# RG-LRU, expert mixture, mLSTM, attention and feed-forward stages with layer norms

A Trainium2 kernel in Tile, and a series of changes to it. Each change is traced through the code, then its result is given.

The kernel runs eight residual stages over 256 tokens of width 1024, in the order given by `body`, with a layer norm after each. `Stream` loads weight chunks into the `sp` pool and supplies most stages with fp16 tiles from `hp` that each hold a high and a low part; `mm3` multiplies high and low parts in three matmuls, while the expert weights are used as raw fp32. `get`, `done` and `pump` decide when a chunk is prepared and when its slot may be taken again. Matmul results go to PSUM tiles of pool `pj` (four slots of one tag) and pool `po` (one slot for each tag), and are read out by the scalar and vector engines. Tile generates the semaphores and gives out the slots, and `run` opens `tc.manual_schedule()`, so the instructions of an engine stand in the order of the code.

## The inputs

The reference program's inputs, by name, type and shape:

~~~text
x: float32 [1, 256, 1024]
rec_w_in: float32 [1, 1024, 2560]
rec_conv_w: float32 [1, 4, 1280]
rec_conv_b: float32 [1, 1280]
rec_w_r: float32 [1, 16, 80, 80]
rec_b_r: float32 [1, 1280]
rec_w_i: float32 [1, 16, 80, 80]
rec_b_i: float32 [1, 1280]
rec_lambda: float32 [1, 1280]
rec_w_out: float32 [1, 1280, 1024]
att_w_qkv: float32 [0, 1024, 1536]
att_sinks: float32 [0, 16]
att_w_o: float32 [0, 1024, 1024]
moe_w_group: float32 [1, 1024, 4]
moe_b_group: float32 [1, 4]
moe_w_expert: float32 [1, 1024, 32]
moe_b_expert: float32 [1, 32]
moe_w1: float32 [1, 32, 1024, 512]
moe_w3: float32 [1, 32, 1024, 512]
moe_w2: float32 [1, 32, 512, 1024]
ln_g: float32 [1, 2, 1024]
ln_b: float32 [1, 2, 1024]
ffn_w_in_2: float32 [2, 2, 1024, 5632]
ffn_w_out_2: float32 [2, 2, 2816, 1024]
ln_g_2: float32 [2, 3, 1024]
ln_b_2: float32 [2, 3, 1024]
ml_w_in_2: float32 [1, 1024, 3088]
ml_gate_b_2: float32 [1, 16]
ml_norm_g_2: float32 [1, 1024]
ml_w_out_2: float32 [1, 1024, 1024]
at_w_in_2: float32 [1, 1024, 1536]
at_sink_2: float32 [1, 16]
at_w_out_2: float32 [1, 1024, 1024]
~~~

## The kernel

This version passes the check below. Parts that the changes do not touch are left out, as marked.

~~~python
import math
from contextlib import ExitStack
import numpy as np
import concourse.bass as bass
import concourse.tile as tile
from concourse import mybir
F32 = mybir.dt.float32
F16 = mybir.dt.float16
I32 = mybir.dt.int32
AF = mybir.ActivationFunctionType
OP = mybir.AluOpType
AX = mybir.AxisListType.X
P = 128
S = 256
D = 1024
KD = D // P
NT = S // P
D_RNN = 1280
CT = D_RNN // P
BW = 80
N_EXP = 32
CAP = 32
D_EXP = 512
D_FF = 2816
NF = D_FF // P
H = 4
DV = 256
NQ = 16
HD = 64
EPS = 1e-5
ALPHA1 = 2.0 ** 0.25
ALPHA2 = 4.0 ** 0.25
WIN = 128
BIG = 1e30
SW = 256.0
SX = 16.0
SH = 4.0
SY = 4.0
CE = 2048
RAW = 2
GATE_PAIRS = [[kt for kt in range(CT)
# ... lines 42 to 44 left out
N_PAIRS = sum(len(x) for x in GATE_PAIRS)
GATE_M_PER_CHUNK = 5
GATE_COLS = max(sum(len(x) for x in GATE_PAIRS[m:m + GATE_M_PER_CHUNK])
                for m in range(0, CT, GATE_M_PER_CHUNK)) * P
class Stream:
# ... lines 50 to 62 left out
    def add(self, ap, cols, kind, pool="s"):
        self.chunks.append((ap, cols, kind, pool))
        return len(self.chunks) - 1
    def _slot(self, pool, c, dtype):
        live = self.live[pool]
        while live and live[0][1]:
            live.pop(0)
        if len(live) >= self.cap[pool]:
            return None
        live.append([c, False])
        if pool == "s":
            return self.spool.tile([P, CE], F32, tag="w", name=f"ws{c}")
        if dtype == F32:
            return self.hpool.tile([P, CE], F32, tag="wp", name=f"wm{c}")
        return self.hpool.tile([P, 2, CE], F16, tag="wp", name=f"wp{c}")
    def _free(self, pool, c):
        for e in self.live[pool]:
            if e[0] == c:
                e[1] = True
# ... lines 82 to 97 left out
    def give(self, name, ap):
        self.given[name] = ap
        self.loads()
# ... lines 101 to 126 left out
    def pump(self, n=1):
        self.loads()
        if not self.hold:
            for _ in range(n):
                if self.prep_at >= self.limit or not self.prep_one():
                    break
        self.loads()
    def get(self, c):
        while self.prep_at <= c:
            if not self.prep_one():
                raise RuntimeError(f"chunk {c} cannot be had")
        self.loads()
        if self.chunks[c][2] == "raw":
            return self.stage[c]
        return self.pair[c]
    def done(self, c):
        if self.chunks[c][2] == "raw":
            self.stage.pop(c, None)
            if self.chunks[c][3] in self.cap:
                self._free(self.chunks[c][3], c)
        else:
            self.pair.pop(c, None)
            self._free("h", c)
class Build:
    def __init__(self, tc, ins, out, ns=7, nh=7, stages=None):
        self.tc, self.nc, self.i, self.out = tc, tc.nc, ins, out
        self.ns, self.nh = ns, nh
        self.stages = stages
    def mm3(self, ps, w, x, first, last, swap=False):
        mm = self.nc.tensor.matmul
        wh, wl = w
        xh, xl = x
        a = ((wh, xh), (wl, xh), (wh, xl))
        for n, (l, r) in enumerate(a):
            mm(ps, l, r, start=first and n == 0, stop=last and n == 2)
    def run(self):
        with ExitStack() as ctx:
            tc, nc = self.tc, self.nc
            ctx.enter_context(tc.manual_schedule())
            self.cp = ctx.enter_context(tc.tile_pool(name="cp", bufs=1))
            self.act = ctx.enter_context(tc.tile_pool(name="act", bufs=1))
            sp = ctx.enter_context(tc.tile_pool(name="sp", bufs=self.ns))
            hp = ctx.enter_context(tc.tile_pool(name="hp", bufs=self.nh))
            self.pj = ctx.enter_context(tc.tile_pool(name="pj", bufs=4, space=bass.MemoryType.PSUM))
            self.po = ctx.enter_context(tc.tile_pool(name="po", bufs=1, space=bass.MemoryType.PSUM))
# ... lines 172 to 175 left out
    def bank(self, name):
        return self.pj.tile([P, 512], F32, tag="pj", name=name)
# ... lines 178 to 180 left out
        def seq(key, ap, kind):
            self.c[key] = [st.add(ap[n], ap.shape[-1], kind) for n in range(ap.shape[0])]
# ... lines 183 to 215 left out
    def const_tile(self, shape, dtype, name):
        return self.cp.tile(shape, dtype, name=name)
    def consts(self):
# ... lines 219 to 236 left out
        self.xa = self.act.tile([P, NT, D], F32, name="xa")
        nc.scalar.dma_start(self.xa, i["x_tok"])
        self.xhl = self.act.tile([P, CE], F32, name="xhl")
        xhl = self.xhl.bitcast(F16).rearrange("p (a k s) -> p a k s", a=2, k=KD)
        self.xh, self.xl = xhl[:, 0], xhl[:, 1]
        self.rr = self.act.tile([P, NT, D], F32, name="rr")
    def ln_rows(self, n):
        t = self.act.tile([P, 2, D], F32, tag="lnr", name=f"lnr{n}")
        self.nc.gpsimd.dma_start(t, self.i["ln_row"][n:n + 1].to_broadcast([P, 2, D]))
        self.lnr = t
    def rstd(self, out, var, eps):
        nc = self.nc
        nc.gpsimd.tensor_scalar_add(out, var, eps)
        nc.gpsimd.tensor_tensor(out, out, self.mhalf.to_broadcast(list(out.shape)), op=OP.pow)
    def ln_a(self, n, tt, src, rc):
        nc = self.nc
        r = self.rr[:, tt]
        mv = self.ln_stats(n, tt, r, [
            lambda h=h: nc.vector.scalar_tensor_tensor(r[:, h * 512:(h + 1) * 512], self.xa[:, tt, h * 512:(h + 1) * 512],
                                                       rc, src[h], op0=OP.mult, op1=OP.add) for h in range(2)])
        return r, mv
    def ln_stats(self, n, tt, r, make):
        nc = self.nc
        stt = self.act.tile([P, 2, 6], F32, tag="bst", bufs=2, name=f"bst{n}_{tt}")
        mv = self.act.tile([P, 3], F32, tag="mv", bufs=2, name=f"mv{n}_{tt}")
        for m in make:
            m()
        for h in range(2):
            nc.vector.bn_stats(stt[:, h], r[:, h * 512:(h + 1) * 512])
        nc.vector.bn_aggr(mv[:, 0:2], stt)
        return mv
    def ln_z(self, z, r, mv, eps):
        self.rstd(mv[:, 2:3], mv[:, 1:2], eps)
        for h in range(2):
            s = slice(h * 512, (h + 1) * 512)
            self.nc.vector.tensor_scalar(z[:, s], r[:, s], mv[:, 0:1], mv[:, 2:3], op0=OP.subtract, op1=OP.mult)
        return z
    def ln_t(self, n, tt, z, split=True, defer=False):
        nc = self.nc
        tab = self.lns if split else self.lnc
        xs = self.act.tile([P, KD, P], F32, tag="xs", bufs=2, name=f"xs{n}_{tt}")
        t0 = tt * P
        ps = [self.po.tile([P, 512], F32, tag=f"po{tt}{h}", name=f"lt{n}_{tt}{h}") for h in range(2)]
        def high(h):
            ks = slice(4 * h, 4 * h + 4)
            nc.scalar.activation(self.xh[:, ks, t0:t0 + P], xs[:, ks, :], AF.Copy)
        for h in range(2):
            for k in range(4):
                kk = 4 * h + k
                nc.tensor.transpose(ps[h][:, k * P:(k + 1) * P], z[:, kk * P:(kk + 1) * P], self.ident)
        for h in range(2):
            for k in range(4):
                kk = 4 * h + k
                src, g, b = ps[h][:, k * P:(k + 1) * P], tab[:, 0, n, kk:kk + 1], tab[:, 1, n, kk:kk + 1]
                if k == 3 or defer and k == 1:
                    nc.scalar.activation(xs[:, kk, :], src, AF.Identity, scale=g, bias=b)
                else:
                    nc.vector.tensor_scalar(xs[:, kk, :], src, g, b, op0=OP.mult, op1=OP.add)
            if split and not defer:
                high(h)
        def lows():
            for h in range(2):
                ks = slice(4 * h, 4 * h + 4)
                nc.vector.tensor_tensor(self.xl[:, ks, t0:t0 + P], xs[:, ks, :], self.xh[:, ks, t0:t0 + P],
                                        op=OP.subtract)
        def both():
            high(0)
            high(1)
            lows()
        if defer:
            return xs, both
        if split:
            lows()
        return xs
    def ln_x(self, tt, z):
        nc = self.nc
        nc.gpsimd.tensor_tensor(self.xa[:, tt], z, self.lnr[:, 0], op=OP.mult)
        nc.gpsimd.tensor_tensor(self.xa[:, tt], self.xa[:, tt], self.lnr[:, 1], op=OP.add)
    def ln_final(self, tt, r, mv, eps):
        nc = self.nc
        self.rstd(mv[:, 2:3], mv[:, 1:2], eps)
        sl = [slice(h * 512, h * 512 + 512) for h in range(2)]
        for s in sl:
            nc.vector.scalar_tensor_tensor(r[:, s], r[:, s], mv[:, 0:1], self.lnr[:, 0, s], op0=OP.subtract, op1=OP.mult)
        for n, s in enumerate(sl):
            nc.vector.scalar_tensor_tensor(r[:, s], r[:, s], mv[:, 2:3], self.lnr[:, 1, s], op0=OP.mult, op1=OP.add)
            (nc.sync, nc.scalar)[n].dma_start(self.out[tt * P:(tt + 1) * P, s], r[:, s])
    def x3(self, k, ts=slice(0, S)):
        return self.xh[:, k, ts], self.xl[:, k, ts]
    def wpair(self, t, a, b):
        return t[:, 0, a:b], t[:, 1, a:b]
    def out_proj(self, n, key, yh, yl, nk, scale, alpha, fill, split=True, final=False, order=None, hooks={}):
# ... lines 329 to 331 left out
        po = [[self.po.tile([P, 512], F32, tag=f"po{t}{h}", name=f"po{n}_{t}{h}") for h in range(2)] for t in range(2)]
        used = {}
        def step(t, k):
# ... lines 335 to 337 left out
            for h in range(2):
                self.mm3(po[t][h], (yh[:, k, t * P:(t + 1) * P], yl[:, k, t * P:(t + 1) * P]),
                         self.wpair(w, o + h * 512, o + h * 512 + 512), k == 0, k == nk - 1)
            used[c] = used.get(c, 0) + 1
            if used[c] == 4:
                st.done(c)
            if t == 0 or used[c] == 4:
                st.pump(2)
        rc, eps = alpha * scale, EPS * scale * scale
        if order is None:
            order = [(0, k) for k in range(lead)]
# ... lines 349 to 382 left out
    def rglru(self):
        nc, st, i = self.nc, self.st, self.i
        with ExitStack() as ctx:
            wk = ctx.enter_context(self.tc.tile_pool(name="rg", bufs=2))
            xc = wk.tile([P, CT, S], F32, bufs=1, name="xc")
            aa = wk.tile([P, CT, S], F32, bufs=1, name="aa")
            vv = wk.tile([P, CT, S], F32, bufs=1, name="vv")
            mm_ = wk.tile([P, CT, S], F32, bufs=1, name="mm_")
# ... lines 391 to 415 left out
            g = wk.tile([P, 6, CT], F32, bufs=1, name="rgp")
# ... lines 417 to 424 left out
            xrp = [wk.tile([P, S + 4], F32, bufs=1, name=f"xrp{n}") for n in range(3)]
# ... lines 426 to 429 left out
            def gate(m):
# ... lines 431 to 444 left out
                tr = wk.tile([P, S], F32, name=f"tr{m}", tag="tr")
                ti = wk.tile([P, S], F32, name=f"ti{m}", tag="ti")
# ... lines 447 to 454 left out
            def conv(m, p):
                t = xrp[m % 3]
                nc.scalar.activation(t[:, 3:3 + S], p[:, :S], AF.Copy, scale=inv)
                x = xc[:, m]
                nc.vector.tensor_scalar(x, t[:, 0:S], rp[:, cw, m:m + 1], rp[:, cb, m:m + 1], op0=OP.mult, op1=OP.add)
                for k in range(1, 4):
                    nc.vector.scalar_tensor_tensor(x, t[:, k:k + S], rp[:, cw + k, m:m + 1], x, op0=OP.mult, op1=OP.add)
# ... lines 462 to 472 left out
            def gelu(m):
                gl[m] = wk.tile([P, S], F32, name=f"gl{m}", tag="tr")
                nc.scalar.activation(gl[m], ps.pop(m)[:, :S], AF.Gelu_apprx_tanh, scale=inv)
            yb = {}
            def mix(m):
                nc.vector.tensor_tensor(vv[:, m], vv[:, m], mm_[:, m], op=OP.mult)
                nc.vector.tensor_tensor_scan(vv[:, m], aa[:, m], vv[:, m], 0.0, op0=OP.mult, op1=OP.add)
                yb[m] = wk.tile([P, S], F32, name=f"yy{m}", tag="ti")
                nc.vector.scalar_tensor_tensor(yb[m], vv[:, m], 0.5 * SY, gl[m], op0=OP.mult, op1=OP.mult)
                nc.scalar.activation(yh[:, m], yb[m], AF.Copy)
            def low(m):
                nc.vector.tensor_tensor(yl[:, m], yb[m], yh[:, m], op=OP.subtract)
# ... lines 485 to 499 left out
            self.xs = {}
            def fill(tt, part, xs):
                self.xs[tt] = xs
                if part == 1:
                    return
                for k in range(KD):
                    nc.tensor.matmul(self.logits[:, tt * 36:tt * 36 + 36], xs[:, k], self.wr[:, k], start=k == 0,
                                     stop=k == KD - 1)
            self.wr = self.act.tile([P, KD, 36], F32, name="wr")
            nc.scalar.dma_start(self.wr, i["moe_r"])
            self.out_proj(0, "rec_out", yh, yl, CT, SY * SW, ALPHA1, fill, split=False)
    def softplus(self, pool, z, shape, name):
        nc = self.nc
        t = [pool.tile(shape, F32, bufs=1, name=f"{name}{n}") for n in range(4)]
        self.log1pexp(t, z)
        nc.vector.scalar_tensor_tensor(t[3], z, 0.0, t[2], op0=OP.max, op1=OP.add)
        return t[3]
    def log1pexp(self, t, z):
        nc = self.nc
        V = nc.vector
# ... lines 520 to 529 left out
    def router_consts(self):
        nc = self.nc
        V = nc.vector
        T = lambda shape, name: self.cp.tile(shape, F32, name=name)
# ... lines 534 to 547 left out
    def router(self, wk):
        nc = self.nc
        T = lambda shape, name: wk.tile(shape, F32, bufs=1, name=name)
        V = nc.vector
        jf, jm, ones = self.jf, self.jm, self.ones
        L = T([P, NT, 36], "L")
        V.tensor_tensor(L, self.logits[:, :72].rearrange("p (t n) -> p t n", t=NT),
                        self.rb[:, None, :].to_broadcast([P, NT, 36]), op=OP.add)
        G = L[:, :, 0:4]
# ... lines 557 to 567 left out
        M = T([P, 3, NT, 32], "M")
        X = T([P, NT, 32], "X")
# ... lines 570 to 587 left out
        R = p[:, 0:64].rearrange("p (t e) -> p t e", t=NT)
# ... lines 589 to 599 left out
        def gates():
            gg = T([P, NT, 1], "gg")
            V.tensor_reduce(gg, ge, axis=AX, op=OP.add)
            V.reciprocal(gg, gg)
            V.tensor_scalar(gt[:, :, 0:1], gt[:, :, 1:2], 1.0, None, op0=OP.add)
            V.reciprocal(gt[:, :, 0:1], gt[:, :, 0:1])
            V.tensor_tensor(gt[:, :, 0:1], gt[:, :, 0:1], gg, op=OP.mult)
            V.tensor_tensor(gt[:, :, 1:2], gt[:, :, 1:2], gt[:, :, 0:1], op=OP.mult)
        def spill():
# ... lines 609 to 618 left out
            flag = wk.tile([P, 1], I32, bufs=1, name="flag")
# ... lines 620 to 622 left out
    def moe(self, fill):
        nc, st, i = self.nc, self.st, self.i
        V = nc.vector
        with ExitStack() as ctx:
            wk = ctx.enter_context(self.tc.tile_pool(name="mo", bufs=2))
            flat = lambda t: t.rearrange("p a b -> p (a b)")
            acc = wk.tile([P, NT, D], F32, bufs=1, name="acc")
            yb = wk.tile([P, 2, D], F32, bufs=1, name="yb")
            hx = wk.tile([P, 4, D_EXP], F32, bufs=1, name="hx")
            slot, gt, gates, spill = self.router(wk)
            lnr = self.act.tile([P, 2, D], F32, tag="lnr", name="lnrw")
# ... lines 634 to 638 left out
            sq = wk.tile([P, nq, NT, 2], F32, bufs=1, name="sq")
# ... lines 640 to 642 left out
            def select(q):
                oh = wk.tile([P, NT, P], F32, name=f"oh{q}", tag="oh")
                og = wk.tile([P, NT, P], F32, name=f"og{q}", tag="og")
                t2 = wk.tile([P, NT, P], F32, name=f"ot{q}", tag="ot")
# ... lines 647 to 650 left out
                xg = wk.tile([P, KD, P], F32, name=f"xg{q}", tag="xg")
# ... lines 652 to 661 left out
                for t in range(NT):
                    V.tensor_scalar(og[:, t], og[:, t], gt[:, t, 0:1], None, op0=OP.mult)
                    V.scalar_tensor_tensor(og[:, t], t2[:, t], gt[:, t, 1:2], og[:, t], op0=OP.mult, op1=OP.add)
                p = self.bank(f"st{q}")
                for t in range(NT):
                    nc.tensor.transpose(p[:, t * P:(t + 1) * P], og[:, t], self.ident)
                sT = wk.tile([P, S], F32, name=f"sT{q}", tag="sT")
                nc.scalar.activation(sT, p[:, :S], AF.Copy)
                return xg, sT
            def quad_in(q, xg):
                hp = {}
                for m in ("w1", "w3"):
                    hp[m] = self.bank(f"h{m}{q}")
                for h in range(2):
                    for m in ("w1", "w3"):
                        ws = [st.get(self.c["moe"][q, m, h, e]) for e in range(4)]
                        for k in range(4):
                            for e in range(4):
                                r = slice(e * CAP, (e + 1) * CAP)
                                nc.tensor.matmul(hp[m][r, :], xg[:, 4 * h + k, r], ws[e][:, k * 512:(k + 1) * 512],
                                                 start=h == 0 and k == 0, stop=h == 1 and k == 3)
                        for e in range(4):
                            st.done(self.c["moe"][q, m, h, e])
# ... lines 685 to 689 left out
            def quad_t(q, hd):
                p = self.bank(f"ht{q}")
                for k in range(4):
                    nc.tensor.transpose(p[:, k * P:(k + 1) * P], hd[:, k * P:(k + 1) * P], self.ident)
                hT = hx[:, 2 + q % 2].rearrange("p (k s) -> p k s", k=4)
                nc.scalar.activation(hT, p.rearrange("p (k s) -> p k s", k=4), AF.Copy)
                return hT
            def quad_out(q, hT, sT):
                yp = [self.po.tile([P, 512], F32, tag=f"po0{n}", name=f"yp{q}_{n}") for n in range(2)]
                for h in range(2):
                    ws = [st.get(self.c["moe"][q, "w2", h, e]) for e in range(4)]
                    if q == nq - 1 and h == 1:
                        steps = [[(e, k) for e in (0, 1)] for k in (0, 1)] + [[(2, 0)], [(2, 1), (3, 0)], [(3, 1)]]
                    else:
                        steps = [[(e, k) for e in range(4)] for k in range(2)]
                    for step in steps:
                        for n in range(2):
                            for e, k in step:
                                r = slice(e * CAP, (e + 1) * CAP)
                                nc.tensor.matmul(yp[n][r, :], hT[:, 2 * h + k, r],
                                                 ws[e][:, k * D + n * 512:k * D + n * 512 + 512],
                                                 start=h == 0 and k == 0, stop=h == 1 and k == 1)
                    for e in range(4):
                        st.done(self.c["moe"][q, "w2", h, e])
                    st.loads()
                y = yb[:, q % 2]
                for n in range(2):
                    nc.scalar.activation(y[:, n * 512:(n + 1) * 512], yp[n], AF.Copy)
                return y
            def combine_mm(q, y, sT, t, n):
                if q == nq - 1 and t == 1:
                    c = self.bank(f"cb{q}_{t}{n}")
                else:
                    c = self.po.tile([P, 512], F32, tag=f"po1{n}", name=f"cb{q}_{t}{n}")
                nc.tensor.matmul(c, sT[:, t * P:(t + 1) * P], y[:, n * 512:(n + 1) * 512], start=True, stop=True)
                return c
            def combine_add(c, t, n):
                s = slice(n * 512, (n + 1) * 512)
                V.tensor_tensor(acc[:, t, s], acc[:, t, s], c, op=OP.add)
            def combine(q, y, sT):
                for t in range(NT):
                    for n in range(2):
                        combine_add(combine_mm(q, y, sT, t, n), t, n)
            nxt = select(0)
            prev = None
            for q in range(nq):
                xg, sT = nxt
                hd = quad_in(q, xg)
                if q + 1 < nq:
                    nxt = select(q + 1)
                if prev:
                    combine(*prev)
                hT = quad_t(q, hd)
                if q == nq - 1:
                    st.limit = len(st.chunks)
                prev = (q, quad_out(q, hT, sT), sT)
# ... lines 746 to 749 left out
                if q == 3:
                    self.ln_rows(1)
            st.hold = True
            c = {(t, n): combine_mm(*prev, t, n) for t in range(NT) for n in range(2)}
            stt = wk.tile([P, NT, 2, 6], F32, bufs=1, name="mst")
            mv = wk.tile([P, NT, 3], F32, bufs=1, name="mmv")
            def stat(t, n):
                combine_add(c[t, n], t, n)
                V.bn_stats(stt[:, t, n], acc[:, t, n * 512:(n + 1) * 512])
            def agg(t):
                V.bn_aggr(mv[:, t, 0:2], stt[:, t])
                self.rstd(mv[:, t, 2:3], mv[:, t, 1:2], EPS)
            def norm(t):
                for n in range(2):
                    s = slice(n * 512, (n + 1) * 512)
                    V.tensor_scalar(self.rr[:, t, s], acc[:, t, s], mv[:, t, 0:1], mv[:, t, 2:3], op0=OP.subtract,
                                    op1=OP.mult)
            stat(0, 0)
            stat(0, 1)
            agg(0)
            stat(1, 0)
            norm(0)
            xs0, split0 = self.ln_t(1, 0, self.rr[:, 0], defer=True)
            stat(1, 1)
            agg(1)
            norm(1)
            fill(0, 0, xs0)
            xs1, split1 = self.ln_t(1, 1, self.rr[:, 1], defer=True)
            for part in range(1, RAW):
                fill(0, part, xs0)
            for t in range(NT):
                self.ln_x(t, self.rr[:, t])
            split0()
            split1()
            for part in range(RAW):
                fill(1, part, xs1)
            st.hold = False
            st.pump(2)
    def overflow(self, wk, acc, hx, yb, gov, flag):
        nc, i = self.nc, self.i
        V = nc.vector
        n = nc.values_load(flag[0:1, 0:1], min_val=0, max_val=2 * S)
        with self.tc.If(n > 0):
            hT = yb[:, 1].rearrange("p (k s) -> p k s", k=4)
            sg = hx[:, 0, 0:S]
            g2 = wk.tile([P, NT, N_EXP], F32, bufs=1, name="ovg")
            wb = [hx[:, 1], hx[:, 3]]
            with self.tc.For_i(0, N_EXP, 1) as e:
                flat = {m: i["moe_" + m][bass.ds(e, 1)].rearrange("a h p c -> p (a h) c") for m in ("w1", "w3", "w2")}
                for f in range(4):
                    ps = self.bank(f"ovp{f}")
                    for n_, m in enumerate(("w1", "w3")):
                        for h in range(2):
# ... lines 803 to 811 left out
                for nn in range(2):
                    ps = [self.bank(f"ovo{nn}{t}") for t in range(NT)]
                    for f in range(4):
                        nc.sync.dma_start(wb[f % 2], flat["w2"][:, f // 2, (f % 2) * D + nn * 512:(f % 2) * D + nn * 512 + 512])
                        for t in range(NT):
                            nc.tensor.matmul(ps[t], hT[:, f, t * P:(t + 1) * P], wb[f % 2], start=f == 0, stop=f == 3)
                    for t in range(NT):
                        s = slice(nn * 512, nn * 512 + 512)
                        V.scalar_tensor_tensor(acc[:, t, s], ps[t], gov[:, t, 0:1], acc[:, t, s], op0=OP.mult, op1=OP.add)
                V.tensor_copy(g2[:, :, 0:N_EXP - 1], gov[:, :, 1:N_EXP])
                V.tensor_copy(gov[:, :, 0:N_EXP - 1], g2[:, :, 0:N_EXP - 1])
    def ffn_fill(self, f):
        st = self.st
        self.__dict__.setdefault("jb", {})
        def fill(tt, part, xs):
            for j in range(2 * part, 2 * part + 2):
                w = st.get(self.c["ffn_in", f][j])
                if tt == 0:
                    self.jb[f, j] = self.bank(f"j{f}_{j}")
                for a in range(2):
                    self.ffn_mm(self.jb[f, j], w, a, slice(tt * P, (tt + 1) * P))
                if tt == 1:
                    st.done(self.c["ffn_in", f][j])
                    if j < 3:
                        st.pump(1)
        return fill
    def raw_fill(self, f):
        st = self.st
        self.__dict__.setdefault("jb", {})
        def fill(tt, j, xs):
            c = self.c["ffn_in", f][j]
            w = st.get(c)
            if tt == 0:
                self.jb[f, j] = self.bank(f"j{f}_{j}")
            for a in range(2):
                o = a * S + tt * P
                for k in range(KD):
                    b = (k * 2 + a) * P
                    self.nc.tensor.matmul(self.jb[f, j][:, o:o + P], w[:, b:b + P], xs[:, k], start=k == 0,
                                          stop=k == KD - 1)
            if tt == 1:
                st.done(c)
        return fill
    def ffn_mm(self, p, w, a, ts):
        for k in range(KD):
            o = (k * 2 + a) * P
            self.mm3(p[:, a * S + ts.start:a * S + ts.stop], self.wpair(w, o, o + P), self.x3(k, ts), k == 0,
                     k == KD - 1)
    def ffn(self, f, n, nfill, final=False):
        nc, st = self.nc, self.st
        with ExitStack() as ctx:
            wk = ctx.enter_context(self.tc.tile_pool(name=f"ff{f}", bufs=3))
            self.ln_rows(n)
            hh = wk.tile([P, NF, S], F16, bufs=1, name=f"hh{f}")
            hl = wk.tile([P, NF, S], F16, bufs=1, name=f"hl{f}")
            hv = {}
            def evac(j, p):
                inv = 1.0 / (SX if f == 0 and j < RAW else SX * SW)
                sg = wk.tile([P, S], F32, name=f"sg{f}_{j}", tag="sg")
                nc.scalar.activation(sg, p[:, :S], AF.Silu, scale=inv)
                hv[j] = wk.tile([P, S], F32, name=f"hv{f}_{j}", tag="hv")
                nc.vector.scalar_tensor_tensor(hv[j], p[:, S:], SH * inv, sg, op0=OP.mult, op1=OP.mult)
                if j:
                    split(j - 1)
            def split(j):
                nc.scalar.activation(hh[:, j], hv[j], AF.Copy)
                nc.vector.tensor_tensor(hl[:, j], hv[j], hh[:, j], op=OP.subtract)
# ... lines 879 to 892 left out
    def ml_fill(self):
        st = self.st
        self.mb = {}
        def fill(tt, part, xs):
            ts = slice(tt * P, (tt + 1) * P)
            if tt == 0:
                for n in (0, 1) if part == 0 else (2, 3):
                    self.mb[n] = self.bank(f"mb{n}")
            if part == 0:
                c = self.c["ml_g"][0]
                w = st.get(c)
                for a in range(2):
                    for k in range(KD):
                        o = (k * 2 + a) * 64
                        self.mm3(self.mb[0][0:64, a * S + tt * P:a * S + (tt + 1) * P], self.wpair(w, o, o + 64),
                                 self.x3(k, ts), k == 0, k == KD - 1)
                if tt == 1:
                    st.done(c)
                    self.ml_gates()
            for m in (0, 1) if part == 0 else (2, 3, 4, 5):
                self.qk_mm(self.mb[1 + m // 2], m, ts, "ml_qk", tt == 1)
        return fill
    def ml_gates(self):
        V = self.nc.vector
        inv = 1.0 / (SX * SW)
        self.gz = self.act.tile([64, S], F32, name="gz")
        self.gi = self.act.tile([64, S], F32, name="gi")
        V.tensor_scalar(self.gz, self.mb[0][0:64, 0:S], inv, self.gb[:, 0:1], op0=OP.mult, op1=OP.add)
        V.tensor_scalar(self.gi, self.mb[0][0:64, S:2 * S], inv, self.gb[:, 1:2], op0=OP.mult, op1=OP.add)
        self.st.pump(1)
        self.st.hold = True
    def qk_mm(self, p, m, ts, key, last):
        st = self.st
        c = self.c[key][m // 2]
        w = st.get(c)
        b = (m % 2) * S
        for k in range(KD):
            o = ((m % 2) * KD + k) * P
            self.mm3(p[:, b + ts.start:b + ts.stop], self.wpair(w, o, o + P), self.x3(k, ts), k == 0, k == KD - 1)
        if last and m % 2:
            st.done(c)
            st.pump(1)
    def mlstm(self, n, nfill):
        nc, st, i = self.nc, self.st, self.i
        V = nc.vector
        inv = 1.0 / (SX * SW)
        with ExitStack() as ctx:
            wk = ctx.enter_context(self.tc.tile_pool(name="ml", bufs=2))
            self.ln_rows(n)
            one = lambda shape, name, dtype=F32: wk.tile(shape, dtype, bufs=1, name=name)
            ng = one([P, D], "ng")
            nc.gpsimd.dma_start(ng, i["ml_ng"].to_broadcast([P, D]))
            yh = one([P, KD, S], "myh", F16)
            yl = one([P, KD, S], "myl", F16)
            qT = one([P, H, S], "qT")
            kT = one([P, H, S], "kT")
# ... lines 949 to 954 left out
            self.log1pexp([g[1], g[2], lf], z)
            V.scalar_tensor_tensor(lf, z, 0.0, lf, op0=OP.min, op1=OP.subtract)
            ones = one([64, S], "mones")
            nc.gpsimd.memset(ones, 1.0)
            def scan(out, a, b, op0, op1):
                V.tensor_tensor_scan(out[0:32], a[0:32], b[0:32], 0.0, op0=op0, op1=op1)
                V.tensor_tensor_scan(out[32:64, ::-1], a[32:64, ::-1], b[32:64, ::-1], 0.0, op0=op0, op1=op1)
            evac = lambda dst, p, sc: nc.scalar.activation(dst, p.rearrange("p (h s) -> p h s", h=2), AF.Copy, scale=sc)
            ks = inv * (D // (2 * H)) ** -0.5
            evac(qT[:, 0:2], self.mb[1], inv)
            evac(qT[:, 2:4], self.mb[2], inv)
            evac(kT[:, 0:2], self.mb[3], ks)
            st.hold = False
            st.pump(1)
            scan(gg, ones, lf, OP.mult, OP.add)
            V.tensor_tensor(bb, bb, gg, op=OP.subtract)
            scan(mm, bb, bb, OP.max, OP.max)
            V.tensor_tensor(gg, gg, mm, op=OP.add)
            nc.scalar.activation(gg, gg, AF.Exp, scale=-1.0)
            st.pump(1)
            st.hold = True
            pk = self.bank("mk6")
            for m in (6, 7):
                self.qk_mm(pk, m, slice(0, S), "ml_qk", True)
            evac(kT[:, 2:4], pk, ks)
            def tok_proj(h, j):
                c = self.c["ml_vo"][2 * h + j]
                w = st.get(c)
                p = self.bank(f"vo{h}{j}")
                for t in range(NT):
                    for k in range(KD):
                        self.mm3(p[:, t * DV:(t + 1) * DV], self.x3(k, slice(t * P, (t + 1) * P)),
                                 self.wpair(w, k * DV, (k + 1) * DV), k == 0, k == KD - 1)
                st.done(c)
                st.pump(2)
                return p
            cols = one([P, 4, 64], "cols")
            bc, ec = (lambda t, r: cols[:, t, r:r + 1]), (lambda t, r: cols[:, 2 + t, r:r + 1])
            vE, W, og = {}, {}, {}
            def emit_v(h):
                p = tok_proj(h, 0)
                vE[h] = wk.tile([P, NT, DV + 1], F32, name=f"vE{h}", tag="vE")
                nc.gpsimd.memset(vE[h][:, :, DV:DV + 1], 1.0)
                nc.scalar.activation(vE[h][:, :, 0:DV], p.rearrange("p (t d) -> p t d", t=NT), AF.Copy, scale=inv)
            def emit_w(h):
                pm = self.bank(f"pm{h}")
                for d in range(2):
                    r = 32 * d + h
                    nc.tensor.matmul(pm[:, d * S:(d + 1) * S], self.ident[0:64, r:r + 1].to_broadcast([64, P]), mm,
                                     start=True, stop=True)
                ps = self.bank(f"ps{h}")
                for s in range(NT):
                    nc.tensor.matmul(ps[:, s * S:(s + 1) * S], kT[:, h, s * P:(s + 1) * P], qT[:, h], start=True,
                                     stop=True)
                w = wk.tile([P, 2, 3, P], F32, name=f"W{h}", tag="W")
                W[h] = w
                for d in range(2):
                    r = 32 * d + h
                    b = d * S
                    full = (0, 1) if d == 0 else (1, 0)
                    for t in range(NT):
                        V.scalar_tensor_tensor(w[:, d, t], pm[:, b + t * P:b + (t + 1) * P], bc(t, r), hiF[:, d],
                                               op0=OP.subtract, op1=OP.max)
                    V.tensor_scalar(w[:, d, 2], pm[:, b + full[1] * P:b + (full[1] + 1) * P], bc(full[0], r), 0.0,
                                    op0=OP.subtract, op1=OP.max)
                nc.scalar.activation(w, w, AF.Exp, scale=-1.0)
                for d in range(2):
                    for t in range(NT):
                        V.tensor_tensor(w[:, d, t], w[:, d, t], ps[:, t * S + t * P:t * S + t * P + P], op=OP.mult)
                    s, tt = (0, 1) if d == 0 else (1, 0)
                    V.tensor_tensor(w[:, d, 2], w[:, d, 2], ps[:, s * S + tt * P:s * S + tt * P + P], op=OP.mult)
            def emit_o(h):
                p = tok_proj(h, 1)
                o = wk.tile([P, NT, DV], F32, name=f"og{h}", tag="og")
                nc.scalar.activation(o, p.rearrange("p (t d) -> p t d", t=NT), AF.Tanh, scale=0.5 * inv)
                for t in range(NT):
                    V.scalar_tensor_tensor(o[:, t], o[:, t], 1.0, ng[:, h * DV:(h + 1) * DV], op0=OP.add, op1=OP.mult)
                og[h] = o
            def emit_pv(h, alt=False):
                w, v = W[h], vE[h]
                pv = {}
                for t in range(NT):
                    for d in range(2):
                        if alt:
                            p = self.bank(f"pv{h}{t}{d}")
                        else:
                            p = self.po.tile([P, 512], F32, tag=f"po{t}{d}", name=f"pv{h}{t}{d}")
                        both = (t == 1 and d == 0) or (t == 0 and d == 1)
                        nc.tensor.matmul(p[:, 0:DV + 1], w[:, d, t], v[:, t], start=True, stop=not both)
                        if both:
                            nc.tensor.matmul(p[:, 0:DV + 1], w[:, d, 2], v[:, 1 - t], start=False, stop=True)
                        pv[t, d] = p
                return pv
            def emit_h(h, pv):
                hn = wk.tile([P, NT, DV], F32, name=f"hn{h}", tag="hn")
                st6 = wk.tile([P, NT, 6], F32, name=f"ms{h}", tag="ms")
                mv = wk.tile([P, NT, 2], F32, name=f"mv{h}", tag="mvh")
                rs = wk.tile([P, NT], F32, name=f"rs{h}", tag="rsh")
                dn = wk.tile([P, NT, 2], F32, name=f"dn{h}", tag="dn")
                for t in range(NT):
                    for d in range(2):
                        nc.scalar.activation(dn[:, t, d:d + 1], pv[t, d][:, DV:DV + 1], AF.Abs)
                V.tensor_tensor(dn, dn, cols[:, 2:4, h:h + 33:32], op=OP.max)
                V.reciprocal(dn, dn)
                for t in range(NT):
                    nc.scalar.activation(hn[:, t], pv[t, 0][:, 0:DV], AF.Copy, scale=dn[:, t, 0:1])
                    V.scalar_tensor_tensor(hn[:, t], pv[t, 1][:, 0:DV], dn[:, t, 1:2], hn[:, t], op0=OP.mult, op1=OP.add)
                for t in range(NT):
# ... lines 1063 to 1066 left out
                for t in range(NT):
                    V.scalar_tensor_tensor(hn[:, t], hn[:, t], mv[:, t, 0:1], og[h][:, t], op0=OP.subtract, op1=OP.mult)
                for t in range(NT):
                    V.tensor_scalar(hn[:, t], hn[:, t], rs[:, t:t + 1], None, op0=OP.mult)
                return hn
            def emit_y(h, hn):
                p = self.bank(f"my{h}")
                for k in range(2):
                    for t in range(NT):
                        nc.tensor.transpose(p[:, k * S + t * P:k * S + (t + 1) * P], hn[:, t, k * P:(k + 1) * P],
                                            self.ident)
                pr = p.rearrange("p (k s) -> p k s", k=2)
                s = slice(2 * h, 2 * h + 2)
                nc.scalar.activation(yh[:, s], pr, AF.Copy, scale=0.5 * SY)
                V.scalar_tensor_tensor(yl[:, s], pr, 0.5 * SY, yh[:, s], op0=OP.mult, op1=OP.subtract)
            emit_v(0)
            pc = self.bank("pcols")
            for n_, src in ((0, bb), (2, gg)):
                for t in range(NT):
                    nc.tensor.transpose(pc[:, (n_ + t) * 64:(n_ + t + 1) * 64], src[:, t * P:(t + 1) * P],
                                        self.ident[0:64, 0:64])
            V.tensor_copy(cols, pc[:, 0:256].rearrange("p (a b) -> p a b", a=4))
            emit_w(0)
            st.hold = False
            emit_o(0)
            hn = None
            for h in range(H - 1):
                emit_v(h + 1)
                emit_w(h + 1)
                emit_o(h + 1)
                pv = emit_pv(h)
                if hn is not None:
                    emit_y(h - 1, hn)
# ... lines 1100 to 1103 left out
            order = [(0, k) for k in range(4)] + [(1, 0), (1, 1), (0, 4), (0, 5), (0, 6), (0, 7)]
            self.out_proj(n, "ml_out", yh, yl, KD, SY * SW, ALPHA2, nfill, order=order,
                          hooks={4: lambda: emit_y(H - 2, hn2), 8: lambda: emit_y(H - 1, hn)})
    def at_fill(self):
        self.ab = {}
        def fill(tt, part, xs):
            ts = slice(tt * P, (tt + 1) * P)
            for m in range(4 * part, 4 * part + 4):
                if tt == 0 and m % 2 == 0:
                    self.ab[m // 2] = self.bank(f"ab{m}")
                self.qk_mm(self.ab[m // 2], m, ts, "at_qkv", tt == 1)
        return fill
    def attention(self, n, nfill):
        nc, st, i = self.nc, self.st, self.i
        V = nc.vector
        inv = 1.0 / (SX * SW)
        NPR = NQ // 2
        with ExitStack() as ctx:
            wk = ctx.enter_context(self.tc.tile_pool(name="at", bufs=2))
            self.ln_rows(n)
            one = lambda shape, name, dtype=F32: wk.tile(shape, dtype, bufs=1, name=name)
# ... lines 1125 to 1131 left out
            nv = wk.tile([P, 2, 3 * P], F32, tag="abt", name="nv")[:, 0]
# ... lines 1133 to 1136 left out
            V.tensor_tensor(nd, nd, nv, op=OP.add)
            def evac_qk(dst, p, scale):
                nc.scalar.activation(dst, p.rearrange("p (h s) -> p h s", h=2), AF.Copy, scale=scale)
            qs = inv * HD ** -0.5
            evac_qk(kT, self.ab[0], inv)
            for m2 in range(3):
                evac_qk(qT[:, 2 * m2:2 * m2 + 2], self.ab[m2 + 1], qs)
            def q_proj(m2):
                p = self.bank(f"aq{m2}")
                for m in range(2 * m2 + 2, 2 * m2 + 4):
                    self.qk_mm(p, m, slice(0, S), "at_qkv", True)
                evac_qk(qT[:, 2 * m2:2 * m2 + 2], p, qs)
# ... lines 1149 to 1159 left out
            def heads(pr):
                kt, x = divmod(pr, 4)
                return 8 * kt + x, 8 * kt + 4 + x
            E_, R_, PT = {}, {}, {}
            def score(pr):
                kt = pr // 4
                if pr % 2:
                    e = self.act.tile([P, D], F32, tag="xs", bufs=2, name=f"ae{pr}")
# ... lines 1168 to 1170 left out
                sm = wk.tile([P, 6, 4], F32, name=f"asm{pr}", tag="asm", bufs=4)
                bt = wk.tile([P, 2, 3 * P], F32, name=f"abt{pr}", tag="abt")
# ... lines 1173 to 1175 left out
                for a in range(2):
                    ps[a] = self.po.tile([P, 512], F32, tag=f"po{pr % 2}{a}", name=f"asc{pr}{a}")
# ... lines 1178 to 1197 left out
            DG = {}
            def diag(pr):
                sm = R_.pop(pr)
                V.tensor_tensor(sm[:, 4], sm[:, 4], sm[:, 3], op=OP.add)
                V.reciprocal(sm[:, 5], sm[:, 4])
                dg = wk.tile([P, 4, P], F32, name=f"adg{pr}", tag="adg")
                for c in range(4):
                    V.tensor_scalar(dg[:, c], self.ident, sm[:, 5, c:c + 1], None, op0=OP.mult)
                DG[pr] = dg
            def turn(pr):
                e, dg = E_.pop(pr), DG.pop(pr)
                for a in range(2):
# ... lines 1210 to 1214 left out
                    x = wk.tile([P, NT, S], F32, name=f"apT{pr}{a}", tag="apT", bufs=4)
                    nc.scalar.activation(x, p.rearrange("p (s t) -> p s t", s=NT), AF.Copy)
                    PT[pr, a] = x
            AO = {}
# ... lines 1219 to 1228 left out
            def low(pr):
                V.scalar_tensor_tensor(ol[:, pr], AO.pop(pr)[:, :S], SY, oh[:, pr], op0=OP.mult, op1=OP.subtract)
# ... lines 1231 to 1263 left out
    def body(self):
        self.rglru()
        self.moe(self.raw_fill(0))
        self.ffn(0, 2, self.ml_fill())
        self.mlstm(3, self.ffn_fill(1))
        self.ffn(1, 4, self.ffn_fill(2))
        self.ffn(2, 5, self.at_fill())
        self.attention(6, self.ffn_fill(3))
        self.ffn(3, 7, None, final=True)
def tiles(w, cols=P):
    k, m = w.shape
    return w.reshape(k // P, P, m // cols, cols).transpose(2, 1, 0, 3)
def pack2(t):
    n, p, k, c = t.shape
    return t.reshape(n // 2, 2, p, k, c).transpose(0, 2, 1, 3, 4).reshape(n // 2, p, 2 * k * c)
def rows2(w):
    k, m = w.shape
    return w.reshape(k // (2 * P), 2, P, m).transpose(0, 2, 1, 3).reshape(k // (2 * P), P, 2 * m)
def cols_of(v):
    return v.reshape(-1, P).T
# ... lines 1284 to 1354 left out
def kernel(**inputs):
# ... lines 1356 to 1359 left out
    ins = {n: nc.dram_tensor("in_" + n, a.shape, mybir.dt.from_np(a.dtype), kind="ExternalInput").ap()
           for n, a in arrays.items()}
    out = nc.dram_tensor("out_0_dram", (S, D), F32, kind="ExternalOutput").ap()
# ... lines 1363 to 1367 left out
~~~

## The check

Each version is built for the chip and then run in the instruction-level simulator with its race detector on. The run must end, and the outputs must be finite and agree with the reference within bounds. A version can fail by a data race (a PSUM bank conflict among them), a semaphore race, a deadlock, NaN or inf, wrong values, a read of memory that it has not written, or a refusal by the build. The simulator fills memory that was never written with NaN and refuses most reads of bytes that still belong to an earlier tile. Tile gives a tile its slot at its first write; tiles of one tag take their slots in the order in which the code first writes them, while other ready work may be reordered; a deadlock over slots is found when the kernel is built.

## Change 1, to the kernel above

~~~diff
--- before.py
+++ after.py
@@ -972,7 +972,6 @@
             V.tensor_tensor(gg, gg, mm, op=OP.add)
             nc.scalar.activation(gg, gg, AF.Exp, scale=-1.0)
             st.pump(1)
-            st.hold = True
             pk = self.bank("mk6")
             for m in (6, 7):
                 self.qk_mm(pk, m, slice(0, S), "ml_qk", True)
@@ -1087,7 +1086,6 @@
                                         self.ident[0:64, 0:64])
             V.tensor_copy(cols, pc[:, 0:256].rearrange("p (a b) -> p a b", a=4))
             emit_w(0)
-            st.hold = False
             emit_o(0)
             hn = None
             for h in range(H - 1):
~~~

The change removes from `mlstm` the setting of `st.hold` before `mk6` and its clearing after `emit_w(0)`, so `st.pump` may prepare weight chunks in that stretch. Two things are to be checked: whether every `sp` or `hp` slot that a prepared chunk takes is freed by readers issued before its first write, and whether each `ml_qk` and `ml_vo` chunk is still available when `st.get` asks for it.

Within the stretch that loses its hold, `pump` is reached twice: `qk_mm` for `m = 7` ends with `st.done(c)` and `st.pump(1)`, and `tok_proj(0, 0)` ends with `st.done(c)` and `st.pump(2)`. These calls prepare at most three chunks in the stretch, where before they prepared none. A chunk's tile comes from `_slot`, which drops a head entry only when its flag is set and returns `None` while `live` is full. For an `hp` pair that flag is set by `done`, written below the matmuls that read the pair. `_slot` guards `sp` by the same test and never looks at `hold`. The readers of a reused slot thus stand ahead of its new writer.

`get` loops `while self.prep_at <= c` whatever `hold` is, and in the printed lines a prepared pair leaves `self.pair` only in `done(c)`. `ml_qk` chunk 3 is closed at `m = 7`, since `last and m % 2` fails for 6. The `ml_vo` indices `2 * h + j` rise from 0 to 7, each closed by its own `tok_proj`. Preparation follows the index, so a later chunk cannot take a slot ahead of chunk `c`. The earlier `st.hold = False` already leaves the flag clear.

Verdict: it passes the check.

Result: the version passed the check.

## Change 2, on top of change 1

~~~diff
--- before.py
+++ after.py
@@ -1075,9 +1075,11 @@
                         nc.tensor.transpose(p[:, k * S + t * P:k * S + (t + 1) * P], hn[:, t, k * P:(k + 1) * P],
                                             self.ident)
                 pr = p.rearrange("p (k s) -> p k s", k=2)
-                s = slice(2 * h, 2 * h + 2)
-                nc.scalar.activation(yh[:, s], pr, AF.Copy, scale=0.5 * SY)
-                V.scalar_tensor_tensor(yl[:, s], pr, 0.5 * SY, yh[:, s], op0=OP.mult, op1=OP.subtract)
+                for k in range(2):
+                    kk = 2 * h + k
+                    nc.scalar.activation(yh[:, kk], pr[:, k], AF.Copy, scale=ng[:, kk:kk + 1])
+                    V.scalar_tensor_tensor(yl[:, kk], pr[:, k], ng[:, kk:kk + 1], yh[:, kk], op0=OP.mult,
+                                           op1=OP.subtract)
             emit_v(0)
             pc = self.bank("pcols")
             for n_, src in ((0, bb), (2, gg)):
~~~

The change makes `emit_y` write `yh` and `yl` one column block at a time, scaled by `ng[:, kk:kk+1]` instead of the constant `0.5 * SY`. Two things are to be checked: whether `ng[:, kk:kk+1]` holds, on each partition, the factor due to that channel of block `kk`, and whether the factors of `emit_o` and `emit_y` together apply the gain and `0.5 * SY` exactly once.

The tile `ng` has shape `[P, D]` and is filled from `i["ml_ng"].to_broadcast([P, D])`, so every partition holds the same row of 1024 gains. Channels run along its columns. In `emit_y` the transposes put channel `kk * 128 + p` on partition `p` of block `kk = 2 * h + k`. The operand `ng[:, kk:kk + 1]` is column `kk`, which holds the gain of channel `kk` on all 128 partitions. The eight blocks read columns 0 to 7 only; none of their partitions but one gets its own channel's entry.

The gain has already been applied. `emit_o` multiplies by `ng[:, h * DV:(h + 1) * DV]`, and `emit_h` multiplies `hn` by `og[h]`. What was due in `emit_y` was `0.5 * SY`, which is 2.0: the half belongs to `1 + tanh`, and `SY` matches the scale `SY * SW` given to `out_proj`. That constant is now gone, and block `kk` is off by `ng[kk] / 2`. `yl` subtracts `yh` from the same product, so the pair carries the wrong value faithfully. The residual enters with `rc` unchanged, so the layer norm cannot cancel the error and the output is wrong.

Verdict: it gives wrong values.

Result: the version gave wrong values.

~~~text
output 0 (1, 256, 1024): relative error 1.825e-01 (under 2e-2 is asked for); farthest at (0, 182, 842): 1.5412412881851196 for 0.6743876338005066
~~~

## Change 3, on top of change 1

~~~diff
--- before.py
+++ after.py
@@ -288,7 +288,7 @@
             for k in range(4):
                 kk = 4 * h + k
                 src, g, b = ps[h][:, k * P:(k + 1) * P], tab[:, 0, n, kk:kk + 1], tab[:, 1, n, kk:kk + 1]
-                if k == 3 or defer and k == 1:
+                if k == 3:
                     nc.scalar.activation(xs[:, kk, :], src, AF.Identity, scale=g, bias=b)
                 else:
                     nc.vector.tensor_scalar(xs[:, kk, :], src, g, b, op0=OP.mult, op1=OP.add)
@@ -717,10 +717,8 @@
                     nc.scalar.activation(y[:, n * 512:(n + 1) * 512], yp[n], AF.Copy)
                 return y
             def combine_mm(q, y, sT, t, n):
-                if q == nq - 1 and t == 1:
-                    c = self.bank(f"cb{q}_{t}{n}")
-                else:
-                    c = self.po.tile([P, 512], F32, tag=f"po1{n}", name=f"cb{q}_{t}{n}")
+                last = q == nq - 1
+                c = self.po.tile([P, 512], F32, tag=f"po{1 - t if last else 1}{n}", name=f"cb{q}_{t}{n}")
                 nc.tensor.matmul(c, sT[:, t * P:(t + 1) * P], y[:, n * 512:(n + 1) * 512], start=True, stop=True)
                 return c
             def combine_add(c, t, n):
~~~

The change moves the last quad's `t == 1` combine tiles from `self.bank` to the `po0` tags, and gives the deferred `ln_t` block `k == 1` to the vector engine. Two things are to be checked: whether every read of `c[1, n]` is issued ahead of the `ln_t` work that needs its `po0` slot, and whether `yp` is fully copied into `y` before `combine_mm` writes those slots.

For the last quad `combine_mm` now tags `c[1, 0]` as `po00` and `c[1, 1]` as `po01`, each with one slot. `stat(1, 0)` stands ahead of `self.ln_t(1, 0, ...)`, but `stat(1, 1)` stands behind it. `ln_t` takes `ps[0]` on `po00`, which `stat(1, 0)` frees, and `ps[1]` on `po01`, still held by `c[1, 1]`. The first transpose into `ps[1]` therefore waits for the `combine_add` in `stat(1, 1)`. On the vector engine that add stands behind the `tensor_scalar` calls of `ln_t` for blocks 4, 5 and 6, which read `ps[1]`. The Trainium skill, "PSUM — Partial Sum Buffer", gives the vector queue as strict FIFO. Transpose waits for add, add for `tensor_scalar`, `tensor_scalar` for transpose: the circle is closed.

The other place holds. `quad_out` copies `yp[n]` into `y` before it returns, and each combine matmul reads `y`, so the `po0` slots are drained first.

The raw matmuls of `fill` stand on the tensor engine behind the stuck transposes. Their chunks keep their `sp` slots, so the following weight load cannot get one either.

Verdict: it deadlocks.

Result: the version deadlocked.

~~~text
DeadlockException: Deadlock detected!
Tile lt1_01_3260 (needed by I-3265, InstMatmult from kernel.py::286) is waiting for a slot of tag 'po01' of pool 'po' (bufs=1); all of that tag's slots are held by cb7_11_3243.
Tile ws219_3365 (needed by I-3366, InstDMACopy from kernel.py::96) is waiting for a slot of tag 'w' of pool 'sp' (bufs=7); all of that tag's slots are held by ws212_3151, ws213_3153, ws214_3171, ws215_3227, ws216_3229, ws217_3231, ws218_3233.
If the tiles on a line above must be live at the same time, raise bufs= for their tag or give some of them another tag.
  line 1359, in kernel: with tile.TileContext(nc) as tc:
~~~

## Change 4, to the kernel above

~~~diff
--- before.py
+++ after.py
@@ -1015,9 +1015,9 @@
                     for t in range(NT):
                         V.scalar_tensor_tensor(w[:, d, t], pm[:, b + t * P:b + (t + 1) * P], bc(t, r), hiF[:, d],
                                                op0=OP.subtract, op1=OP.max)
-                    V.tensor_scalar(w[:, d, 2], pm[:, b + full[1] * P:b + (full[1] + 1) * P], bc(full[0], r), 0.0,
-                                    op0=OP.subtract, op1=OP.max)
-                nc.scalar.activation(w, w, AF.Exp, scale=-1.0)
+                    nc.scalar.activation(w[:, d, 2], pm[:, b + full[1] * P:b + (full[1] + 1) * P], AF.Exp,
+                                         bias=bc(full[0], r), scale=-1.0)
+                nc.scalar.activation(w[:, :, 0:2], w[:, :, 0:2], AF.Exp, scale=-1.0)
                 for d in range(2):
                     for t in range(NT):
                         V.tensor_tensor(w[:, d, t], w[:, d, t], ps[:, t * S + t * P:t * S + t * P + P], op=OP.mult)
~~~

The change computes the full block `w[:, d, 2]` in `emit_w` by one `Exp` activation straight from `pm` with bias `bc(full[0], r)`, without the clamp at zero. Two things are to be checked: whether `pm` minus `bc(full[0], r)` is non-negative across that block up to rounding, and whether each part of `w` passes through `Exp` exactly once, with the right sign, before the multiplication by `ps`.

`mm` comes from `scan(mm, bb, bb, OP.max, OP.max)`: rows 0:32 run forward and rows 32:64 run backward, each a running maximum of `bb` that starts from 0.0. `pm` repeats row `32 * d + h` of it on all partitions, and `cols` entries 0 and 1 hold `bb` by token. For `d = 0` the full block takes tokens 128 to 255 of `pm` against sources 0 to 127, all earlier. For `d = 1` it takes tokens 0 to 127 against sources 128 to 255, all of which the backward scan has passed. Each maximum covers its source, so the difference is at least zero, and the clamp had only rounding to remove.

The Trainium skill, "ScalarE: Activation LUTs", gives an ACTIVATE as `func(scale * in + bias)`, with a per-partition bias allowed. `scale=-1.0` with bias `bc(full[0], r)` yields the exponential of minus that difference. `w` has six blocks: two are written this way, and the other four pass through `w[:, :, 0:2]` once, still bounded by `hiF`. The products with `ps` follow all three activations and read the finished blocks.

Verdict: it passes the check.

Result: the version passed the check.

## Change 5, on top of change 1

~~~diff
--- before.py
+++ after.py
@@ -288,7 +288,7 @@
             for k in range(4):
                 kk = 4 * h + k
                 src, g, b = ps[h][:, k * P:(k + 1) * P], tab[:, 0, n, kk:kk + 1], tab[:, 1, n, kk:kk + 1]
-                if k == 3 or defer and k == 1:
+                if k == 3:
                     nc.scalar.activation(xs[:, kk, :], src, AF.Identity, scale=g, bias=b)
                 else:
                     nc.vector.tensor_scalar(xs[:, kk, :], src, g, b, op0=OP.mult, op1=OP.add)
@@ -717,10 +717,8 @@
                     nc.scalar.activation(y[:, n * 512:(n + 1) * 512], yp[n], AF.Copy)
                 return y
             def combine_mm(q, y, sT, t, n):
-                if q == nq - 1 and t == 1:
-                    c = self.bank(f"cb{q}_{t}{n}")
-                else:
-                    c = self.po.tile([P, 512], F32, tag=f"po1{n}", name=f"cb{q}_{t}{n}")
+                last = q == nq - 1
+                c = self.po.tile([P, 512], F32, tag=f"po{1 - t if last else 1}{n}", name=f"cb{q}_{t}{n}")
                 nc.tensor.matmul(c, sT[:, t * P:(t + 1) * P], y[:, n * 512:(n + 1) * 512], start=True, stop=True)
                 return c
             def combine_add(c, t, n):
@@ -769,14 +767,13 @@
             agg(0)
             stat(1, 0)
             norm(0)
-            xs0, split0 = self.ln_t(1, 0, self.rr[:, 0], defer=True)
             stat(1, 1)
             agg(1)
+            xs0, split0 = self.ln_t(1, 0, self.rr[:, 0], defer=True)
             norm(1)
-            fill(0, 0, xs0)
+            for part in range(RAW):
+                fill(0, part, xs0)
             xs1, split1 = self.ln_t(1, 1, self.rr[:, 1], defer=True)
-            for part in range(1, RAW):
-                fill(0, part, xs0)
             for t in range(NT):
                 self.ln_x(t, self.rr[:, t])
             split0()
@@ -1075,9 +1072,11 @@
                         nc.tensor.transpose(p[:, k * S + t * P:k * S + (t + 1) * P], hn[:, t, k * P:(k + 1) * P],
                                             self.ident)
                 pr = p.rearrange("p (k s) -> p k s", k=2)
-                s = slice(2 * h, 2 * h + 2)
-                nc.scalar.activation(yh[:, s], pr, AF.Copy, scale=0.5 * SY)
-                V.scalar_tensor_tensor(yl[:, s], pr, 0.5 * SY, yh[:, s], op0=OP.mult, op1=OP.subtract)
+                for k in range(2):
+                    kk = 2 * h + k
+                    nc.scalar.activation(yh[:, kk], pr[:, k], AF.Copy, scale=ng[:, kk:kk + 1])
+                    V.scalar_tensor_tensor(yl[:, kk], pr[:, k], ng[:, kk:kk + 1], yh[:, kk], op0=OP.mult,
+                                           op1=OP.subtract)
             emit_v(0)
             pc = self.bank("pcols")
             for n_, src in ((0, bb), (2, gg)):
~~~

The change puts the last `t == 1` combine tiles on the `po0` tags, moves the first deferred `ln_t` after `agg(1)`, regroups the fills, and scales `emit_y` by columns of `ng`. Two things are to be checked: whether all reads of `c[1, n]` are issued before `ln_t` reuses its slot, and whether `ng[:, kk:kk+1]` holds each channel's due factor, given the multiplication in `emit_o`.

The last quad's `c[1, 0]` and `c[1, 1]` occupy `po00` and `po01`, one slot each. Their only readers are the `combine_add` calls in `stat(1, 0)` and `stat(1, 1)`, and both now stand above `self.ln_t(1, 0, ...)`, which follows `agg(1)`. For their slots, the transposes into `po00` and `po01` wait only for adds already written. `ln_t(1, 1)` uses `po10` and `po11`, freed by `stat(0, 0)` and `stat(0, 1)`. The regrouped fills still open the banks of parts 0 and 1 at `tt == 0`, before `tt == 1` adds its columns. This place holds.

`ng` is loaded through `to_broadcast([P, D])`, so its columns are channels and every partition holds the same row. After the transposes in `emit_y`, partition `p` of block `kk` is channel `kk * 128 + p`, yet `ng[:, kk:kk + 1]` gives the gain of channel `kk` to all 128 partitions. `emit_o` has already multiplied each channel by its own gain, and the due factor here was `0.5 * SY`, or 2.0. Each block is off by `ng[kk] / 2` against a residual scaled by `rc` as before, so the normalised output has wrong values.

Verdict: it gives wrong values.

Result: the version gave wrong values.

~~~text
output 0 (1, 256, 1024): relative error 1.825e-01 (under 2e-2 is asked for); farthest at (0, 182, 842): 1.5412408113479614 for 0.6743876338005066
~~~
